# A change to a kernel

A Trainium2 kernel in raw Bass. Each change is traced through the code before it is run; then its result is given, and at the end why.

## The inputs

From the reference program:

~~~python
D_MODEL = 1024
BATCH = 1
SEQ = 512
DEPTH = 1
N_MEM = 256
FOX_HEADS = 8
FOX_HEAD_DIM = D_MODEL // 16
FOX_WIDTH = FOX_HEADS * FOX_HEAD_DIM
Q_BLOCK = 128
HGRN_HEADS = 4
HGRN_KEY_DIM = D_MODEL // 16
HGRN_VAL_DIM = D_MODEL // 16
HGRN_KEY_WIDTH = HGRN_HEADS * HGRN_KEY_DIM
HGRN_WIDTH = HGRN_HEADS * HGRN_VAL_DIM
HGRN_CHUNK = 16
CONV_CH = D_MODEL // 4
CONV_GROUPS = 4
CONV_WIDTH = 31
MIX_WIDTH = FOX_WIDTH + HGRN_WIDTH + CONV_CH
IN_SIZES = (FOX_WIDTH, FOX_WIDTH, FOX_WIDTH, FOX_HEADS,
            HGRN_KEY_WIDTH, HGRN_KEY_WIDTH, HGRN_WIDTH, HGRN_WIDTH,
            CONV_CH, CONV_CH)
IN_WIDTH = 3 * FOX_WIDTH + FOX_HEADS + 2 * HGRN_KEY_WIDTH + 2 * HGRN_WIDTH + 2 * CONV_CH
XATT_HEADS = 4
XATT_HEAD_DIM = D_MODEL // XATT_HEADS
N_GROUPS = 4
EXPERTS_PER_GROUP = 4
EXPERT_TOPK = 2
EXPERT_FF = D_MODEL // 4
EPS = 1e-6
kernel_name = "hybrid_fox_hgrn2_conformer_hmoe"
~~~

The reference program's inputs, by name, type and shape:

~~~text
x: float32 [1, 512, 1024]
mem: float32 [1, 256, 1024]
mix_norm_g: float32 [1, 1024]
w_in: float32 [1, 1024, 3080]
fox_f_bias: float32 [1, 8]
fox_norm_g: float32 [1, 512]
hgrn_lb_logits: float32 [1, 256]
hgrn_norm_g: float32 [1, 256]
conv_w: float32 [1, 31, 256]
conv_b: float32 [1, 256]
conv_norm_g: float32 [1, 256]
conv_norm_b: float32 [1, 256]
w_out: float32 [1, 1024, 1024]
xatt_norm_g: float32 [1, 1024]
mem_norm_g: float32 [1024]
w_xq: float32 [1, 1024, 1024]
w_xkv: float32 [1, 1024, 2048]
w_xo: float32 [1, 1024, 1024]
ffn_norm_g: float32 [1, 1024]
w_group: float32 [1, 1024, 4]
b_group: float32 [1, 4]
w_router: float32 [1, 1024, 16]
b_router: float32 [1, 16]
w_gate: float32 [1, 4, 4, 1024, 256]
w_up: float32 [1, 4, 4, 1024, 256]
w_down: float32 [1, 4, 4, 256, 1024]
final_norm_g: float32 [1024]
~~~

## The kernel

This version passes the check below. Parts that the changes do not touch are left out, as marked.

~~~python
from contextlib import ExitStack
import concourse.bass as bass
from concourse import mybir
F32 = mybir.dt.float32
F16 = mybir.dt.float16
BF16 = mybir.dt.bfloat16
I32 = mybir.dt.int32
U32 = mybir.dt.uint32
ALU = mybir.AluOpType
ACT = mybir.ActivationFunctionType
AX_X = mybir.AxisListType.X
P = 128
EPS = 1e-6
LOWEST = -3.0e38
D = 1024
S = 512
M = 256
FH, FD = 8, 64
FW = FH * FD
HH, HD = 4, 64
HW = HH * HD
CHUNK = 16
# ... lines 23 to 25 left out
NG, NE = 4, 4
EX = NG * NE
FF = 256
DC = D // P
ST = S // P
MT = M // P
HP = HH // 2
NCH = S // CHUNK
CPT = P // CHUNK
# ... lines 35 to 50 left out
QW = 32
NQ = P // QW
CAP = 3 * QW
NP = EX * CAP // P
# ... lines 55 to 60 stand in the diff
def done_after(p):
    g, j = divmod(p, 3)
    return [4 * g + j] + ([4 * g + 3] if j == 2 else [])
def homes(count):
    home = dict(zip(TAKEN, range(count)))
    for e, f in zip(TAKEN[count:], [f for p in range(NP) for f in done_after(p)]):
        home[e] = home[f]
    return home
def refills(count):
    waiting = TAKEN[count:]
    out = []
    for p in range(NP):
# ... lines 73 to 79 left out
def build(nc, x, mem, mix_norm_g, w_in, fox_f_bias, fox_norm_g, hgrn_lb_logits, hgrn_norm_g,
# ... lines 81 to 83 left out
    with ExitStack() as ctx:
        def sb(name, shape, dt=F32):
            return ctx.enter_context(nc.sbuf_tensor(name, shape, dt))
        def sem(name):
            return ctx.enter_context(nc.semaphore(name))
        x_sb = sb("x_sb", [P, ST, D])
        n_sb = sb("n_sb", [P, ST, D])
        hT = sb("hT", [P, DC, S])
        W = sb("W", [P, SLOTS, DC, SLOT_COLS])
        Dn = sb("Dn", [P, SLOTS, 2, D])
        A = sb("A", [P, 12288])
        states = sb("states", [P, NCH + 1, HD])
        identf = sb("identf", [P, P])
# ... lines 97 to 110 left out
        ss = sb("ss", [P, 3 * ST + MT + ST])
        rstd = sb("rstd", [P, 3 * ST + MT + ST])
        epsb = sb("epsb", [P, 1])
        IW = HW + FH
        slot2 = W[:, 2].rearrange("p c n -> p (c n)")
# ... lines 116 to 138 left out
        lfa, lfb, ones8 = (catT[0:FH, c] for c in (3, 1, 2))
# ... lines 140 to 151 left out
        nA = A[:, 0:4096].rearrange("p (t d) -> p t d", t=ST)
        junk = A[:, 5632:7680].rearrange("p (b d) -> p b d", b=2)
        xg = A[:, 0:2048].rearrange("p (b d) -> p b d", b=2)
        xgT = A[:, 2048:4096].rearrange("p (b c t) -> p b c t", b=2, c=DC)
        sg = A[:, 4096:4608].rearrange("p (b f) -> p b f", b=2)
        hid = A[:, 4608:5120].rearrange("p (b f) -> p b f", b=2)
        hidT = A[:, 5120:5632].rearrange("p (b k t) -> p b k t", b=2, k=2)
        ysb = A[:, 5632:7680].rearrange("p (b d) -> p b d", b=2)
        fgain = A[:, 7680:8704]
        room = [8704]
        def small(*shape, dt=F32, parts=P):
            n = 1
            for k in shape:
                n *= k
            at = room[0]
            room[0] += n
            ap = A[0:parts, at:at + n]
            if dt is not F32:
                ap = ap.bitcast(dt)
            names = " ".join("abc"[:len(shape)])
            return ap.rearrange(f"p ({names}) -> p {names}", **{k: m for k, m in zip("abc", shape)}) if len(shape) > 1 else ap
        logits = small(ST, NG + EX)
        beats, ties = small(ST, 4, 4), small(ST, 4, 4)
        grank, ghot, erank, ehot = small(ST, 4), small(ST, 4), small(ST, 4), small(ST, 4)
        gtop, gsum, etop, esum = small(ST), small(ST), small(ST), small(ST)
        gexp, esel, eexp = small(ST, 4), small(ST, 4), small(ST, 4)
        spread = small(ST, 4, 4)
        picked, weight = small(ST, EX), small(ST, EX)
# ... lines 180 to 185 stand in the diff
        over = small(1, dt=I32)
        ov_token = small(1, dt=U32)
        pickedb = A[:, room[0]:room[0] + 32].bitcast(BF16).rearrange("p (t e) -> p t e", t=ST)
        lgT = A[0:NG + EX, 10240:10240 + S]
        pick = A[:, 10752:11520].bitcast(F16).rearrange("p (t j r) -> p t j r", t=ST, j=4)
        rowm16 = A[:, 11520:11528].bitcast(F16).rearrange("p (t j) -> p t j", t=ST)
        tokg16 = A[:, 11528:11536].bitcast(F16).rearrange("p (t g) -> p t g", t=ST)
        srow = states[:, 17:, :].rearrange("p a b -> p (a b)")
        wgr = srow[:, 0:160].rearrange("p (c n) -> p c n", c=DC)
        rbias = srow[:, 160:180]
        ranks = srow[:, 192:320]
        before = srow[:, 320:384].bitcast(BF16)
        onesb = srow[:, 384:448].bitcast(BF16)
        lower = srow[:, 448:464].rearrange("p (i j) -> p i j", i=4)
        ebase = srow[:, 464:480]
# ... lines 201 to 212 stand in the diff
        params_in = sem("params_in")
        mem_in = sem("mem_in")
        w_in_slot = [sem(f"w_loaded{i}") for i in range(SLOTS)]
# ... lines 216 to 290 left out
        router_step = sem("router_step")
# ... lines 292 to 303 left out
        slots_done = sem("slots_done")
        n_stored = sem("n_stored")
# ... lines 306 to 308 left out
        xt_ps = sem("xt_ps")
# ... lines 310 to 313 left out
        ht_ps = sem("ht_ps")
        ht_sb = sem("ht_sb")
        y_ps = sem("y_ps")
# ... lines 317 to 322 stand in the diff
        ov_token_sb = sem("ov_token_sb")
        ov_xg = sem("ov_xg")
        ov_w = sem("ov_w")
# ... lines 326 to 333 left out
        ov_y_sb = sem("ov_y_sb")
        ov_stored = sem("ov_stored")
        fin_in = [[sem(f"fin{k}_in{t}") for k in range(2)] for t in range(ST)]
        fin_sum = sem("fin_sum")
        fin_sq = sem("fin_sq")
        fin_ms = sem("fin_ms")
# ... lines 340 to 348 stand in the diff
        KV_AT = [0, 1, 2, 4, 6, 8, 9, 10, 12, 14, 16]
        CUM_AT = {4 * p + 1 + a: 2 * p + 2 + a for p in range(FH // 2 - 1) for a in range(2)}
        def pair_end(u):
# ... lines 352 to 365 left out
        NORM0 = [0, ST, ST + MT, 2 * ST + MT]
        TURN0 = [2 * n for n in NORM0]
# ... lines 368 to 392 left out
        def parameters(sp):
# ... lines 394 to 396 left out
                row = mem_norm_g if src is None else src[0]
                k = row.shape[0] // P
                sp.dma_start(prow[r:r + k, :], row.rearrange("(c p) -> c p", p=P)).then_inc(params_in, 16)
# ... lines 400 to 405 stand in the diff
                    load_down(sp, e)
            for k in range(2):
                sp.wait_ge(*freed(12 + k))
# ... lines 409 to 413 left out
            def store_rows(t):
                sp.wait_ge(n_done, NORM0[3] + t + 1)
                sp.dma_start(n_dram[t * P:(t + 1) * P, :], nA[:, t, :]).then_inc(n_stored, 16)
# ... lines 417 to 425 left out
            sp.dma_start(fgain, final_norm_g.rearrange("(o d) -> o d", o=1).to_broadcast([P, D])).then_inc(router_in, 16)
            for p in range(NP + 1):
                if p < NP and GU_REFILL[p]:
                    sp.wait_ge(gu_ps, p + 1)
                    for e in GU_REFILL[p]:
                        load_gate_up(sp, e)
                if p >= 1:
                    if DN_REFILL[p - 1]:
# ... lines 434 to 442 stand in the diff
                with sp.Fori(0, OVER_PARTS * EX) as k:
                    e = k % EX
                    sp.dma_start(W[:, 0, :, 0:FF], wg_e[e]).then_inc(ov_w, 16)
# ... lines 446 to 452 stand in the diff
                sp.wait_ge(fin_out, t + 1)
                sp.dma_start(out[0, t * P:(t + 1) * P, :], n_sb[:, t, :]).then_inc(out_done, 16)
            sp.wait_ge(out_done, 16 * ST)
        @block.sync
        def _(sp):
            for t in range(ST):
                sp.dma_start(x_sb[:, t, :], x[0, t * P:(t + 1) * P, :]).then_inc(x_in[t], 16)
# ... lines 460 to 462 left out
            for n, (src, c0) in enumerate(LOADS):
# ... lines 464 to 476 left out
                if n == 9:
                    sp.dma_start(wgr[:, :, 0:NG], rows(w_group[0])).then_inc(router_in, 16)
                    sp.dma_start(wgr[:, :, NG:], rows(w_router[0])).then_inc(router_in, 16)
                    sp.dma_start(rbias[:, 0:NG], b_group.to_broadcast([P, NG])).then_inc(router_in, 16)
                    sp.dma_start(rbias[:, NG:], b_router.to_broadcast([P, EX])).then_inc(router_in, 16)
# ... lines 482 to 488 stand in the diff
                    pool.wait_ge(xt_ps, 2 * (p - 1))
                nc.gpsimd.indirect_dma_start(out=xg[:, p % 2, :], out_offset=None, in_=n_dram,
                                             in_offset=bass.IndirectOffsetOnAxis(ap=token_of[:, p:p + 1], axis=0)).then_inc(xg_in[p % 2], 16)
            def final_root(t):
# ... lines 493 to 501 stand in the diff
            with pool.If(pool.value_load(over[0:1, 0:1]) > 0):
                pool.wait_ge(xt_ps, 2 * NP)
                for k in range(OVER_PARTS * EX):
                    pool.wait_ge(ov_token_sb, k + 1)
# ... lines 506 to 520 stand in the diff
            for n in range(NORM0[stage], NORM0[stage] + tiles):
                pool.wait_ge(ms_done, n + 1)
                nc.gpsimd.tensor_tensor(rstd[:, n:n + 1], ss[:, n:n + 1], mhalf[:, 0:1], ALU.pow).then_inc(rstd_done, 1)
        @block.gpsimd
        def _(pool):
            nc.gpsimd.memset(identf[:, :], 0.0).then_inc(const_step, 1)
# ... lines 527 to 532 left out
            nc.gpsimd.memset(epsb[:, :], EPS).then_inc(consts, 1)
            pool.wait_ge(const_step, 6)
            for m in (identf, identb):
                nc.gpsimd.affine_select(out=m[:, :], in_=m[:, :], compare_op=ALU.not_equal, fill=1.0, base=0,
                                        pattern=[[-1, P]], channel_multiplier=1).then_inc(consts, 1)
            nc.gpsimd.affine_select(out=causal[:, :], in_=causal[:, :], compare_op=ALU.is_ge, fill=1e30, base=0,
                                    pattern=[[-1, P]], channel_multiplier=1).then_inc(consts, 1)
            nc.gpsimd.affine_select(out=chunkmask[:, :], in_=chunkmask[:, :], compare_op=ALU.is_ge, fill=0, base=0,
                                    pattern=[[1, P]], channel_multiplier=-1).then_inc(const_step, 1)
            nc.gpsimd.affine_select(out=chunkcol[:, :], in_=chunkcol[:, :], compare_op=ALU.is_ge, fill=0.0, base=0,
                                    pattern=[[-CHUNK, CPT]], channel_multiplier=1).then_inc(const_step, 1)
            nc.gpsimd.memset(scanmask[:, :].rearrange("p (n j) -> p n j", j=CHUNK)[:, :, 0:1], 0.0).then_inc(consts, 1)
            pool.wait_ge(const_step, 8)
            nc.gpsimd.affine_select(out=chunkmask[:, :], in_=chunkmask[:, :], compare_op=ALU.is_ge, fill=0, base=0,
                                    pattern=[[-CHUNK, CPT], [0, CHUNK]], channel_multiplier=1).then_inc(consts, 1)
            nc.gpsimd.affine_select(out=chunkcol[:, :], in_=chunkcol[:, :], compare_op=ALU.is_ge, fill=0.0,
                                    base=CHUNK - 1, pattern=[[CHUNK, CPT]], channel_multiplier=-1).then_inc(consts, 1)
# ... lines 550 to 573 left out
            nc.gpsimd.iota(ranks, pattern=[[1, P]], base=0, channel_multiplier=0,
                               allow_small_or_imprecise_dtypes=True).then_inc(router_const, 1)
            nc.gpsimd.iota(ranks16, pattern=[[1, P]], base=0, channel_multiplier=0,
                               allow_small_or_imprecise_dtypes=True).then_inc(router_const, 1)
            nc.gpsimd.iota(tokid, pattern=[[P, ST]], base=0, channel_multiplier=1,
                               allow_small_or_imprecise_dtypes=True).then_inc(router_const, 1)
            nc.gpsimd.iota(ebase.rearrange("p (g e) -> p g e", g=NG), pattern=[[3 * P, NG], [P, NE]], base=0, channel_multiplier=0,
                               allow_small_or_imprecise_dtypes=True).then_inc(router_step, 1)
            nc.gpsimd.iota(eover, pattern=[[P, EX]], base=NP * P - CAP - (OVER_ROWS - P), channel_multiplier=0,
                               allow_small_or_imprecise_dtypes=True).then_inc(router_step, 1)
# ... lines 584 to 590 stand in the diff
                                    pattern=[[1, P]], channel_multiplier=-1).then_inc(router_const, 1)
            nc.gpsimd.affine_select(out=lower, in_=lower, compare_op=ALU.is_gt, fill=0.0, base=0,
                                    pattern=[[1, 4], [-1, 4]], channel_multiplier=0).then_inc(router_const, 1)
            root(pool, 2, ST)
            experts_gathers(pool)
        def square(act, stage, t, src, dst):
            n = NORM0[stage] + t
            nc.scalar.activation(dst, src[:, t, :], ACT.Square, accum_out=ss[:, n:n + 1]).then_inc(sq_done, 1)
        def experts_act(act):
            for t in range(ST):
                act.wait_ge(x1_done, 8 + 2 * t + 2)
                square(act, 3, t, x_sb, junk[:, t % 2])
                for u in ([], [], [0], [1, 2, 3])[t]:
                    act.wait_ge(lgt_ps, u + 1)
                    nc.scalar.activation(lgT[:, u * P:(u + 1) * P], PS[4 + 2 * u % 4][0:NG + EX, 0:P], ACT.Copy).then_inc(lgt_sb, 1)
# ... lines 606 to 614 left out
            def turned_hid(p):
# ... lines 616 to 618 left out
                nc.scalar.activation(hidT[:, p % 2], PS[4][:, 0:2 * P].rearrange("p (k t) -> p k t", k=2), ACT.Copy).then_inc(ht_sb, 1)
            def y_half(p):
                act.wait_ge(y_ps, 2 * p + 1)
                if p >= 2:
                    act.wait_ge(y_stored[p % 2], 16 * (p // 2))
                nc.scalar.activation(ysb[:, p % 2, 0:512], PS[5][:, :], ACT.Copy).then_inc(y_act, 1)
            for p in range(NP):
                silu(p)
                if p:
                    y_half(p - 1)
                turned_hid(p)
# ... lines 630 to 650 stand in the diff
                + [("t", hqT[:, c], ACT.Copy) for c in range(2)] + [("t", hfT[:, c], ACT.Sigmoid) for c in range(2)]
                + [("hv", hv[:, t], ACT.Copy) for t in range(ST)] + [("ff", lfa[:, :], ACT.Copy)] + [("t", hgT[:, c], ACT.Silu) for c in range(2)]
                + [("q", qT[:, c], ACT.Copy) for c in range(4)] + [("t", kT[:, c], ACT.Copy) for c in range(4)]
                + [("n", v[:, t], ACT.Copy) for t in range(ST)])
        @block.scalar
        def _(act):
            for t in range(ST):
                act.wait_ge(x_in[t], 16)
                square(act, 0, t, x_sb, n_sb[:, t, :])
            def proj_evac(g0, g1):
                for g in range(g0, g1):
                    kind, dst, fn = PROJ[g]
                    act.wait_ge(proj, g + 1)
                    if kind == "hv":
                        nc.scalar.activation(fft[:, g - 8, :], PS[bank_of(g)][:, HW:IW], ACT.Copy).then_inc(ff_sb, 1)
                    if kind == "ff":
                        nc.scalar.activation(dst, PS[bank_of(g)][0:FH, :], ACT.Copy).then_inc(proj_out, 1)
                    elif kind == "q":
                        nc.scalar.activation(dst, PS[bank_of(g)][:, :], fn, scale=-(FD ** -0.5)).then_inc(proj_out, 1)
                    else:
                        w = dst.shape[-1]
                        nc.scalar.activation(dst, PS[bank_of(g)][:, 0:w], fn).then_inc(proj_out, 1)
# ... lines 673 to 689 left out
            for p in range(HP):
                act.wait_ge(kh_turned, p + 1)
                nc.scalar.activation(khtok[:, p], PS[4 + p][:, :].rearrange("p (t k) -> p t k", t=ST), ACT.Copy).then_inc(kh_out, 1)
            def ho_evac(p):
                act.wait_ge(ho_ps, p + 1)
                act.wait_ge(state_step, 1 + CPT * ST * (p + 1))
                nc.scalar.activation(hob[p], PS[6 + p][:, :], ACT.Copy).then_inc(ho_sb, 1)
            def inv_root(k, src, dst, done):
                nc.scalar.activation(dst, src, ACT.Ln, bias=epsb[:, 0:1]).then_inc(root_step, 1)
                act.wait_ge(root_step, k + 1)
                nc.scalar.activation(dst, dst, ACT.Exp, scale=-0.5).then_inc(done, 1)
# ... lines 701 to 729 left out
            def f_pt(u):
# ... lines 731 to 734 left out
                nc.scalar.activation(fpT[0][:, 0:w], PS[4][:, 0:w], ACT.Copy).then_inc(pt_act, 1)
# ... lines 736 to 741 left out
            def kv_evac(g):
# ... lines 743 to 745 left out
                dst = xkT[:, k] if k < DC else xv[:, (k - DC) % MT, 512 * ((k - DC) // MT):512 * ((k - DC) // MT) + 512]
                act.wait_ge(proj, g + 1)
                nc.scalar.activation(dst, PS[bank_of(g)][:, 0:dst.shape[-1]], ACT.Copy).then_inc(proj_out, 1)
# ... lines 749 to 765 left out
            for c in range(DC):
                g = XQ0 + c
                act.wait_ge(proj, g + 1)
                nc.scalar.activation(xqT[:, c], PS[bank_of(g)][:, :], ACT.Copy).then_inc(proj_out, 1)
            def x_exp(u):
# ... lines 771 to 774 left out
                nc.scalar.activation(xp[:, h % 2, t, :], PS[u % 2][:, 0:M], ACT.Exp, bias=fnm[:, u:u + 1],
                                     scale=(D // XH) ** -0.5, accum_out=frs[:, u:u + 1]).then_inc(xe_done, 1)
            def x_out(h):
                for n in range(2):
                    g = 2 * h + n
                    act.wait_ge(xo_ps, g + 1)
                    nc.scalar.activation(xoT[:, g], PS[6 + n][:, :], ACT.Copy).then_inc(xo_sb, 1)
# ... lines 782 to 788 left out
        def mean_square(dve, stage, t):
            n = NORM0[stage] + t
            dve.wait_ge(sq_done, n + 1)
            nc.vector.tensor_scalar(ss[:, n:n + 1], ss[:, n:n + 1], 1.0 / D, EPS, ALU.mult, ALU.add).then_inc(ms_done, 1)
# ... lines 793 to 795 left out
        def scaled(dve, stage, t, src, dst):
            n = NORM0[stage] + t
            dve.wait_ge(rstd_done, n + 1)
            nc.vector.tensor_scalar(dst[:, t, :], src[:, t, :], rstd[:, n:n + 1], None, ALU.mult).then_inc(n_done, 1)
# ... lines 800 to 807 left out
        def experts_dve(dve):
            steps = [0]
            def link(ins):
                steps[0] += 1
                ins.then_inc(route, 1)
                dve.wait_ge(route, steps[0])
# ... lines 814 to 834 left out
            nc.vector.tensor_tensor(gexp, gl, over_last(gtop, NG), ALU.subtract).then_inc(soft_in, 1)
            rank(gl, grank)
            link(nc.vector.tensor_scalar(ghot, grank, 0.0, None, ALU.is_equal))
            nc.vector.tensor_tensor(tokg16, ghot, over_last(tokid, NG), ALU.mult).then_inc(pick_done, 1)
# ... lines 839 to 841 left out
            nc.vector.tensor_tensor(eexp, esel, over_last(etop, NE), ALU.subtract).then_inc(soft_in, 1)
# ... lines 843 to 853 left out
            for t in range(ST):
                nc.vector.tensor_tensor(pick[:, t], ranks16[:, 0:CAP].rearrange("p (o r) -> p o r", o=1).to_broadcast([P, 4, CAP]),
                                        rowm16[:, t].rearrange("p (e o) -> p e o", o=1).to_broadcast([P, 4, CAP]),
                                        ALU.is_equal).then_inc(pick_done, 1)
            dve.wait_ge(token_ps, 1)
            nc.vector.tensor_copy(token_of, PS[3][:, 0:NP]).then_inc(token_done, 1)
            link(nc.vector.tensor_reduce(most, PS[2][:, 0:EX], AX_X, ALU.max))
            nc.vector.tensor_scalar(over, most, float(CAP), None, ALU.is_gt).then_inc(over_done, 1)
            def combine():
                dve.wait_ge(soft_out, 1)
                link(nc.vector.tensor_reduce(gsum, gexp, AX_X, ALU.add))
# ... lines 865 to 867 left out
                link(nc.vector.tensor_reduce(esum, eexp, AX_X, ALU.add))
                link(nc.vector.reciprocal(esum, esum))
                link(nc.vector.tensor_tensor(eexp, eexp, over_last(esum, NE), ALU.mult))
                link(nc.vector.tensor_tensor(eexp, eexp, over_last(gsum, NE), ALU.mult))
                link(nc.vector.tensor_tensor(weight.rearrange("p t (g e) -> p t g e", g=NG), across_cols(ghot),
                                             across_rows(eexp), ALU.mult))
                link(nc.vector.tensor_tensor(posm, pos, ebase.rearrange("p (o e) -> p o e", o=1).to_broadcast([P, ST, EX]), ALU.add))
                shared = [a.rearrange("p t (g e) -> p t g e", g=NG)[:, :, :, 3] for a in (pos, posm)]
                for k in range(1, CAP // QW):
                    link(nc.vector.tensor_scalar(spread[:, :, :, 0], shared[0], float(k * QW), float(P - QW), ALU.is_ge, ALU.mult))
                    link(nc.vector.tensor_tensor(shared[1], shared[1], spread[:, :, :, 0], ALU.add))
                link(nc.vector.tensor_scalar(part, pos, float(CAP), None, ALU.is_ge))
                link(nc.vector.tensor_tensor(slot, pos, eover.rearrange("p (o e) -> p o e", o=1).to_broadcast([P, ST, EX]), ALU.add))
                link(nc.vector.tensor_tensor(slot, slot, posm, ALU.subtract))
                link(nc.vector.tensor_tensor(slot, slot, part, ALU.mult))
                link(nc.vector.tensor_tensor(slot, slot, posm, ALU.add))
                for k in range(1, OVER_PARTS):
                    link(nc.vector.scalar_tensor_tensor(out=part, in0=pos, scalar=float(CAP + k * P), in1=part, op0=ALU.is_ge, op1=ALU.add))
                link(nc.vector.scalar_tensor_tensor(out=slot, in0=part, scalar=float(OVER_ROWS - P), in1=slot, op0=ALU.mult, op1=ALU.add))
# ... lines 887 to 900 stand in the diff
                    dve.wait_ge(gu_ps, p - 1)
                for k in range(2):
                    dve.wait_ge(xt_ps, 2 * p + k + 1)
# ... lines 904 to 911 left out
            def y_half(p):
                dve.wait_ge(y_ps, 2 * p + 2)
                if p >= 2:
                    dve.wait_ge(y_stored[p % 2], 16 * (p // 2))
                nc.vector.tensor_copy(ysb[:, p % 2, 512:1024], PS[6][:, :]).then_inc(y_dve, 1)
            turned_rows(0)
            for p in range(NP):
                hidden(p)
                if p + 1 < NP:
                    turned_rows(p + 1)
                if p:
# ... lines 923 to 928 stand in the diff
            with dve.If(dve.value_load(over[0:1, 0:1]) > 0):
                dve.wait_ge(gu_ps, NP)
                dve.wait_ge(ht_ps, NP)
                with dve.Fori(0, OVER_PARTS) as q:
                    nc.vector.tensor_scalar(posm, posm, -float(P), None, ALU.add).then_inc(ov_pos, 1)
                    with dve.Fori(0, EX) as e:
                        k = q * EX + e
                        dve.wait_ge(ov_pos, q + 1)
                        for t in range(ST):
                            nc.vector.tensor_scalar(ov_pick[:, t], ranks, posm[:, t, bass.ds(e, 1)], None,
                                                    ALU.is_equal).then_inc(ov_picked, 1)
# ... lines 940 to 948 left out
                        dve.wait_ge(ov_stored, 16 * k + 16)
            with dve.Else():
                pass
# ... lines 952 to 975 stand in the diff
            dve.wait_ge(half_done, 1)
            nc.vector.memset(half64[0:64, 0:64], 1.0 / 64).then_inc(half_done, 1)
            nc.vector.memset(half64[64:128, 64:128], 1.0 / 64).then_inc(half_done, 1)
            for t in range(ST + 1):
                if t < ST:
                    normed(dve, 0, t, x_sb, n_sb)
# ... lines 982 to 991 left out
            nc.vector.tensor_tensor(lbv[:, 0:2], lg, lg, ALU.subtract).then_inc(lb_step, 1)
            dve.wait_ge(lb_step, 1)
            nc.vector.tensor_tensor(lbv[:, 2:4], lbv[:, 0:2], lbv[:, 0:2], ALU.subtract).then_inc(lb_step, 1)
            dve.wait_ge(lb_step, 2)
            nc.vector.tensor_scalar(lbv[:, 4:6], lbv[:, 2:4], -1.0, 1.0, ALU.mult, ALU.add).then_inc(lb_step, 1)
# ... lines 997 to 999 left out
            def conv(c, w0, w1):
                y, a = cgT[:, c], cuT[:, c]
                for w in range(w0, w1):
                    s = w
                    r = R_CW + 2 * (CW - 1 - s) + c
                    if s == 0:
                        dve.wait_ge(conv_a, c + 1)
                        nc.vector.tensor_scalar(y, a, pc[:, r:r + 1], pc[:, R_CB + c:R_CB + c + 1], ALU.mult,
                                                ALU.add).then_inc(conv_y, 1)
                    else:
                        dve.wait_ge(conv_y, c * CW + s)
                        nc.vector.scalar_tensor_tensor(out=y[:, s:S], in0=a[:, 0:S - s], scalar=pc[:, r:r + 1],
                                                       in1=y[:, s:S], op0=ALU.mult, op1=ALU.add).then_inc(conv_y, 1)
# ... lines 1013 to 1019 left out
            for p in range(HP):
                dve.wait_ge(proj_out, 7 + p)
                nc.vector.tensor_scalar(hfT[:, p], hfT[:, p], lbv[:, 4 + p:5 + p], lbv[:, 2 + p:3 + p], ALU.mult,
                                        ALU.add).then_inc(hf_done, 1)
                dve.wait_ge(hf_done, 2 * p + 1)
                nc.vector.tensor_scalar(hk[:, p], hfT[:, p], -1.0, 1.0, ALU.mult, ALU.add).then_inc(hf_done, 1)
            for p in range(HP):
# ... lines 1027 to 1029 left out
                nc.vector.tensor_tensor_scan(hb[:, p], scanmask[:, :], hgl[:, p], 0.0, ALU.mult, ALU.add).then_inc(hb_done, 1)
                dve.wait_ge(hb_done, p + 1)
                b3 = hb[:, p].rearrange("p (n j) -> p n j", j=CHUNK)
                nc.vector.tensor_tensor(hd1[:, p].rearrange("p (n j) -> p n j", j=CHUNK), b3,
                                        b3[:, :, CHUNK // 2:CHUNK // 2 + 1].to_broadcast([P, NCH, CHUNK]),
                                        ALU.subtract).then_inc(hd_done, 1)
                nc.vector.tensor_tensor(hgl[:, p].rearrange("p (n j) -> p n j", j=CHUNK), b3,
                                        b3[:, :, CHUNK - 1:CHUNK].to_broadcast([P, NCH, CHUNK]),
# ... lines 1038 to 1044 stand in the diff
                                           op1=ALU.max).then_inc(lf_dve, 1)
            dve.wait_ge(lf_dve, 2)
            nc.vector.tensor_scalar(lfa[:, :], lfa[:, :], 0.0, None, ALU.min).then_inc(lf_dve, 1)
            dve.wait_ge(he_done, 4 * HP)
            nc.vector.memset(attm.rearrange("p a b c -> p (a b c)"), 0.0).then_inc(att_zero, 1)
            nc.vector.memset(states[:, 0, :], 0.0).then_inc(state_step, 1)
# ... lines 1051 to 1057 stand in the diff
                i = p * ST + t
                dve.wait_ge(u_done, i + 1)
                for n in range(CPT):
                    k = t * CPT + n
                    dve.wait_ge(state_step, 1 + i * CPT + n)
                    nc.vector.scalar_tensor_tensor(
                        out=states[:, k + 1, :], in0=states[:, k, :],
                        scalar=he4[:, p, k * CHUNK + CHUNK - 1:k * CHUNK + CHUNK],
                        in1=PS[2 + i % 2][:, n * HD:(n + 1) * HD], op0=ALU.mult, op1=ALU.add).then_inc(state_step, 1)
# ... lines 1067 to 1077 left out
            for c in range(2):
                dve.wait_ge(cmean, c + 1)
                nc.vector.tensor_tensor(cuT[:, c], cgT[:, c], PS[4 + c][:, :], ALU.subtract).then_inc(cdev, 1)
# ... lines 1081 to 1101 left out
            def f_scores(u, a):
# ... lines 1103 to 1110 left out
                nc.vector.tensor_tensor_reduce(fs[u % 3][a][:, 0:w], PS[2 * (u % 2) + a][:, 0:w], fcum[(2 * p + a) % 4][:, 0:w], 1.0, -LOWEST,
                                               ALU.add, ALU.min, fmx[:, k:k + 1]).then_inc(s_done, 1)
# ... lines 1113 to 1154 left out
            def residual(base, stage, r0):
                for t in range(ST + 1):
                    if t < ST:
                        for n in range(2):
                            dve.wait_ge(wout_ps, base + 2 * t + n + 1)
                            xs = x_sb[:, t, 512 * n:512 * n + 512]
                            nc.vector.tensor_tensor(xs, xs, PS[(2 * t + n) % 4][:, :], ALU.add).then_inc(x1_done, 1)
# ... lines 1162 to 1200 left out
        def turn_group(pe, stage, t, k, bank, src):
            pe.wait_ge(n_done, NORM0[stage] + t + 1)
# ... lines 1203 to 1205 left out
        def experts_pe(pe):
# ... lines 1207 to 1240 left out
            def gate_up(b, s, bank, done):
                for c in range(DC):
                    mm = nc.tensor.matmul(bank[:, :], xgT[:, b, c, :], W[:, s, c, :], start=c == 0, stop=c == DC - 1)
                mm.then_inc(done, 1)
            def gate_up_pass(p):
                b = p % 2
                for c in range(DC):
                    for q, e in enumerate(pass_experts(p)):
# ... lines 1249 to 1256 left out
            def turn_pass(p):
# ... lines 1258 to 1260 left out
                turn_rows(xg, p % 2, xt_ps)
            def down_pass(p):
                pe.wait_ge(ht_sb, p + 1)
                for e in sorted(set(pass_experts(p))):
                    down_loaded(pe, e)
                for n, left in enumerate((y_act, y_dve)):
                    if p:
                        pe.wait_ge(left, p)
                    for k in range(2):
                        for q, e in enumerate(pass_experts(p)):
                            r = slice(q * QW, (q + 1) * QW)
# ... lines 1272 to 1277 stand in the diff
                pe.wait_ge(xt_sb, 2 * p + 2)
                for e in sorted(set(pass_experts(p))):
                    gate_up_loaded(pe, e)
                gate_up_pass(p)
                if p + 1 < NP:
                    turn_pass(p + 1)
                if p:
                    down_pass(p - 1)
                pe.wait_ge(hid_done, p + 1)
# ... lines 1287 to 1292 stand in the diff
                pe.wait_ge(y_act, NP)
                pe.wait_ge(y_dve, NP)
                with pe.Fori(0, OVER_PARTS * EX) as k:
# ... lines 1296 to 1300 left out
                    turn_rows(xg, 0, ov_xt_ps)
# ... lines 1302 to 1306 left out
                    pe.wait_ge(ov_ht_sb, k + 1)
                    for n in range(2):
                        down(0, 0, n, ov_y_ps)
# ... lines 1310 to 1315 stand in the diff
                for k in range(2):
                    i = 2 * t + k
                    if i >= 4:
# ... lines 1319 to 1324 left out
            nc.tensor.transpose(PS[0][:, 0:DC], mixrow[:, :], identf[0:DC, 0:DC]).then_inc(pcol_ps, 1)
            for t in range(ST):
                turn_tile_pe(0, t, n_sb)
            pe.wait_ge(params_in, 12 * 16)
            nc.tensor.transpose(PS[1][:, 0:NR], prow[0:NR, :], identf[0:NR, 0:NR]).then_inc(pcol_ps, 1)
            pe.wait_ge(turn_sb, 2 * ST)
            pe.wait_ge(pcol, 2)
            def across(slot, col, w=P, src=None, n=S):
                src = hT if src is None else src
                def f(bank):
                    for c in range(DC):
                        lhs = W[:, slot, c, col:col + w]
                        mm = nc.tensor.matmul(bank[0:w, 0:n], lhs, src[:, c, 0:n], start=c == 0, stop=c == DC - 1)
                    return mm
                return f
            def along(slot, t, col, w, src=None):
                src = hT if src is None else src
                def f(bank):
                    for c in range(DC):
                        mm = nc.tensor.matmul(bank[:, 0:w], src[:, c, t * P:(t + 1) * P], W[:, slot, c, col:col + w],
# ... lines 1345 to 1409 left out
            def hgrn_out(p):
                pe.wait_ge(att_done, 2 * p + 2)
                pe.wait_ge(state_step, 1 + CPT * ST * (p + 1) - 1)
                bank = PS[6 + p]
# ... lines 1414 to 1437 left out
            pe.wait_ge(half_done, 3)
# ... lines 1439 to 1548 left out
            def project_some(base, n_load, src, k, chunks, first=True, last=True):
                t, n = divmod(k, 2)
                if k >= 4 and first:
                    pe.wait_ge(x1_done, base + k - 3)
# ... lines 1553 to 1649 left out
~~~

## The check

Each version is built for the chip and then run in the instruction-level simulator with its race detector on. The run must end, and the outputs must be finite and agree with the reference within bounds. A version can fail by a data race, a semaphore race, a deadlock, NaN or inf, wrong values, a read of memory that it has not written, or a refusal by the build. The simulator fills memory that was never written with NaN and refuses most reads of bytes that still belong to an earlier tile. The race detector takes semaphore waits and drains, with what follows from them, as order. Queue order serves between TensorE's matmuls and transposes, except in the row-tile case below; on another engine it does not order a compute instruction's write after an earlier compute instruction's read, whatever the distance. It also counts as data races, when nothing orders them, two engines on one PSUM bank and 32-partition quadrant, reads included; two matmuls from different row tiles of one tiling mode into one bank and quadrant; and two Pool instructions in which different Q7 cores both read or both write the same 16 partitions, the cores being counted from each operand's start partition. A wait on an engine's compute instruction covers its earlier compute instructions. Most reads of SBUF or PSUM bytes last written under another tensor's name are refused, padding included.

## Change 1, to the kernel above

~~~diff
--- before.py
+++ after.py
@@ -55,6 +55,8 @@
 TAKEN = [e for g in range(NG) for e in (4 * g, 4 * g + 3, 4 * g + 1, 4 * g + 2)]
 OVER_PARTS = -(-(S - CAP) // P)
 OVER_ROWS = EX * P
+LATE = 2
+ZERO_ROW = (NP - LATE) * P
 def pass_experts(p):
     g, j = divmod(p, 3)
     return [4 * g + j] * 3 + [4 * g + 3]
@@ -180,6 +182,9 @@
         pos, posm, slot, part = small(ST, EX), small(ST, EX), small(ST, EX), small(ST, EX)
         enot, posg = small(ST, 4), small(ST, 4)
         stop_, ssum_, w1st, w2nd = small(ST), small(ST), small(ST), small(ST)
+        late_at = small(LATE, 2, ST)
+        ov_part = small(2, ST)
+        ov_slot = small(2, ST, dt=U32)
         token_of = small(NP, dt=U32)
         slot1, slot2 = small(ST, dt=U32), small(ST, dt=U32)
         most = small(1)
@@ -201,12 +206,18 @@
         tokid = srow[:, 480:482].bitcast(F16)
         ranks16 = srow[:, 484:548].bitcast(F16)
         eover = srow[:, 548:564]
+        zero8 = srow[:, 564:572]
+        spreadT = states[:, 0:16, :].rearrange("p a b -> p (a b)").rearrange("p (l t r) -> p l t r", l=LATE, t=ST)
+        spread_w = A[:, 10240:11264].rearrange("p (l n) -> p l n", l=LATE)
+        late_tmp = A[:, 11536:12048].rearrange("p (t r) -> p t r", t=ST)
+        ov_y = xg[:, 1]
         ov_pick = hTf.bitcast(F16)[:, 0:ST * P].rearrange("p (t r) -> p t r", t=ST)
         gu_at = [W[:, k] for k in range(SLOTS)] + [n_sb[:, :, :].rearrange("p a b -> p (a b)").rearrange("p (c n) -> p c n", c=DC), hT[:, :, :]]
         ygath = W[:, 0:2].rearrange("p a b c -> p (a b c)").rearrange("p (t k d) -> p t k d", t=ST, k=2)
         n_dram = nc.dram_tensor("n_dram", (S, D), F32, kind="Internal").ap()
-        y_dram = nc.dram_tensor("y_dram", ((NP + OVER_PARTS * EX) * P, D), F32, kind="Internal").ap()
-        y_rows = y_dram.rearrange("(e p) d -> e p d", p=P)
+        y_dram = nc.dram_tensor("y_dram", (ZERO_ROW + 1 + OVER_PARTS * OVER_ROWS, D), F32, kind="Internal").ap()
+        y_rows = y_dram[0:ZERO_ROW, :].rearrange("(e p) d -> e p d", p=P)
+        ov_rows = y_dram[ZERO_ROW + 1:, :].rearrange("(e p) d -> e p d", p=P)
         PS = [ctx.enter_context(nc.psum_tensor(f"bank{i}", [P, 512], F32)) for i in range(8)]
         x_in = [sem(f"x_in{t}") for t in range(ST)]
         mix_in = sem("mix_in")
@@ -317,6 +328,8 @@
         y_act = sem("y_act")
         y_dve = sem("y_dve")
         y_stored = [sem(f"y_stored{i}") for i in range(2)]
+        late_done = sem("late_done")
+        late_ps = sem("late_ps")
         ov_pos = sem("ov_pos")
         ov_picked = sem("ov_picked")
         ov_token_ps = sem("ov_token_ps")
@@ -340,9 +353,9 @@
         fin_root = sem("fin_root")
         fin_out = sem("fin_out")
         half_done = sem("half_done")
-        ones_done = sem("ones_done")
         xs_step = sem("xs_step")
         root_step = sem("root_step")
+        LATE_BANKS = [(0, 1), (2, 3), (4, 7), (5, 6)]
         croot = [cgT[:, 0], cgT[:, 1]]
         UNITS = FH // 2 * ST
         TURN_LAG, PV_LAG = 2, 3
@@ -400,6 +413,8 @@
             sp.dma_start(prow[R_CW:NR, :], conv_w[0].rearrange("w (c p) -> (w c) p", p=P)).then_inc(params_in, 16)
             sp.dma_start(fbias[:, :], fox_f_bias[0].rearrange("(h o) -> h o", o=1)).then_inc(params_in, 16)
         def experts_loads(sp):
+            sp.wait_ge(router_step, 5)
+            sp.dma_start(y_dram[ZERO_ROW:ZERO_ROW + 1, :].rearrange("o (p n) -> (o p) n", p=P), zero8).then_inc(n_stored, 16)
             sp.wait_ge(x1_done, 8)
             for e in TAKEN[:DN_HOMES]:
                 if DN_HOME[e] % 2:
@@ -434,9 +449,10 @@
                         sp.wait_ge(y_ps, 2 * p)
                         for e in DN_REFILL[p - 1]:
                             load_down(sp, e)
-                    sp.wait_ge(y_act, p)
-                    sp.wait_ge(y_dve, p)
-                    sp.dma_start(y_rows[p - 1], ysb[:, (p - 1) % 2]).then_inc(y_stored[(p - 1) % 2], 16)
+                    if p <= NP - LATE:
+                        sp.wait_ge(y_act, p)
+                        sp.wait_ge(y_dve, p)
+                        sp.dma_start(y_rows[p - 1], ysb[:, (p - 1) % 2]).then_inc(y_stored[(p - 1) % 2], 16)
             sp.wait_ge(over_done, 1)
             with sp.If(sp.value_load(over[0:1, 0:1]) > 0):
                 sp.wait_ge(y_ps, 2 * NP)
@@ -446,7 +462,7 @@
                     sp.dma_start(W[:, 0, :, FF:2 * FF], wu_e[e]).then_inc(ov_w, 16)
                     sp.dma_start(Dn[:, 0], wd_e[e]).then_inc(ov_w, 16)
                     sp.wait_ge(ov_y_sb, 2 * k + 2)
-                    sp.dma_start(y_rows[k + NP], ysb[:, 0]).then_inc(ov_stored, 16)
+                    sp.dma_start(ov_rows[k], ov_y).then_inc(ov_stored, 16)
             with sp.Else():
                 pass
             for t in range(ST):
@@ -482,7 +498,7 @@
             experts_loads(sp)
         def experts_gathers(pool):
             root(pool, 3, ST)
-            pool.wait_ge(n_stored, 16 * ST)
+            pool.wait_ge(n_stored, 16 * (ST + 1))
             pool.wait_ge(token_done, 1)
             for p in range(NP):
                 if p >= 2:
@@ -493,9 +509,9 @@
                 pool.wait_ge(fin_ms, t + 1)
                 f = 3 * ST + MT + t
                 nc.gpsimd.tensor_tensor(rstd[:, f:f + 1], ss[:, f:f + 1], mhalf[:, 0:1], ALU.pow).then_inc(fin_root, 1)
-            def gather_rows(written):
+            def gather_rows(slots, written):
                 for t in range(ST):
-                    for k, sl in enumerate((slot1, slot2)):
+                    for k, sl in enumerate(slots):
                         nc.gpsimd.indirect_dma_start(out=ygath[:, t, k, :], out_offset=None, in_=written,
                                                      in_offset=bass.IndirectOffsetOnAxis(ap=sl[:, t:t + 1], axis=0)).then_inc(fin_in[t][k], 16)
             pool.wait_ge(over_done, 1)
@@ -506,15 +522,15 @@
                     nc.gpsimd.indirect_dma_start(out=xg[:, 0, :], out_offset=None, in_=n_dram,
                                                  in_offset=bass.IndirectOffsetOnAxis(ap=ov_token[:, 0:1], axis=0)).then_inc(ov_xg, 16)
                 pool.wait_ge(ov_stored, 16 * OVER_PARTS * EX)
-                pool.wait_ge(y_stored[0], 16 * NP // 2)
-                pool.wait_ge(y_stored[1], 16 * NP // 2)
+                pool.wait_ge(y_stored[0], 16 * (NP - LATE) // 2)
+                pool.wait_ge(y_stored[1], 16 * (NP - LATE) // 2)
+                pool.wait_ge(slots_done, 4)
+                gather_rows((ov_slot[:, 0], ov_slot[:, 1]), y_dram)
+            with pool.Else():
+                pool.wait_ge(y_stored[0], 16 * (NP - LATE) // 2)
+                pool.wait_ge(y_stored[1], 16 * (NP - LATE) // 2)
                 pool.wait_ge(slots_done, 2)
-                gather_rows(y_dram)
-            with pool.Else():
-                pool.wait_ge(y_stored[0], 16 * NP // 2)
-                pool.wait_ge(y_stored[1], 16 * NP // 2)
-                pool.wait_ge(slots_done, 2)
-                gather_rows(y_dram[0:NP * P, :])
+                gather_rows((slot1, slot2), y_dram[0:ZERO_ROW + 1, :])
             for t in range(ST):
                 final_root(t)
         def root(pool, stage, tiles):
@@ -584,7 +600,8 @@
             nc.gpsimd.memset(before, 1.0).then_inc(router_step, 1)
             nc.gpsimd.memset(lower, 1.0).then_inc(router_step, 1)
             nc.gpsimd.memset(onesb, 1.0).then_inc(router_const, 1)
-            pool.wait_ge(router_step, 4)
+            nc.gpsimd.memset(zero8, 0.0).then_inc(router_step, 1)
+            pool.wait_ge(router_step, 5)
             nc.gpsimd.iota(ebase.rearrange("p (g e) -> p g e", g=NG)[:, :, 3], pattern=[[3 * P, NG]], base=CAP, channel_multiplier=0,
                                allow_small_or_imprecise_dtypes=True).then_inc(router_const, 1)
             nc.gpsimd.affine_select(out=before, in_=before, compare_op=ALU.is_gt, fill=0.0, base=0,
@@ -630,21 +647,20 @@
             y_half(NP - 1)
             act.wait_ge(over_done, 1)
             with act.If(act.value_load(over[0:1, 0:1]) > 0):
-                act.wait_ge(y_stored[0], 16 * NP // 2)
-                act.wait_ge(y_stored[1], 16 * NP // 2)
+                act.wait_ge(xt_ps, 2 * NP)
                 with act.Fori(0, OVER_PARTS * EX) as k:
                     act.wait_ge(ov_gu, k + 1)
                     nc.scalar.activation(sg[:, 0], PS[2][:, 0:FF], ACT.Silu).then_inc(ov_silu, 1)
                     act.wait_ge(ov_ht_ps, k + 1)
                     nc.scalar.activation(hidT[:, 0], PS[4][:, 0:2 * P].rearrange("p (k t) -> p k t", k=2), ACT.Copy).then_inc(ov_ht_sb, 1)
                     act.wait_ge(ov_y_ps, 2 * k + 2)
-                    nc.scalar.activation(ysb[:, 0, 0:512], PS[5][:, :], ACT.Copy).then_inc(ov_y_sb, 1)
-                    nc.scalar.activation(ysb[:, 0, 512:1024], PS[6][:, :], ACT.Copy).then_inc(ov_y_sb, 1)
+                    nc.scalar.activation(ov_y[:, 0:512], PS[5][:, :], ACT.Copy).then_inc(ov_y_sb, 1)
+                    nc.scalar.activation(ov_y[:, 512:1024], PS[6][:, :], ACT.Copy).then_inc(ov_y_sb, 1)
                     act.wait_ge(ov_stored, 16 * k + 16)
             with act.Else():
                 pass
             for t in range(ST):
-                act.wait_ge(fin_sum, ST + t + 1)
+                act.wait_ge(fin_sum, 2 * ST + 2 * t + 2)
                 nc.scalar.activation(n_sb[:, t, :], x_sb[:, t, :], ACT.Square,
                                      accum_out=ss[:, NORM0[3] + ST + t:NORM0[3] + ST + t + 1]).then_inc(fin_sq, 1)
         PROJ = ([("t", cuT[:, c], ACT.Copy) for c in range(2)] + [("t", cgT[:, c], ACT.Sigmoid) for c in range(2)]
@@ -887,14 +903,36 @@
                 link(nc.vector.tensor_tensor(slot, slot, picked, ALU.mult))
                 link(nc.vector.tensor_reduce(stop_, slot, AX_X, ALU.max))
                 link(nc.vector.tensor_reduce(ssum_, slot, AX_X, ALU.add))
-                nc.vector.tensor_copy(slot2, stop_).then_inc(slots_done, 1)
-                nc.vector.tensor_tensor(slot1, ssum_, stop_, ALU.subtract).then_inc(slots_done, 1)
+                link(nc.vector.tensor_tensor(ssum_, ssum_, stop_, ALU.subtract))
+                for sl, at in ((slot1, ssum_), (slot2, stop_)):
+                    nc.vector.tensor_scalar(sl, at, float(ZERO_ROW), None, ALU.min).then_inc(slots_done, 1)
+                for k, at in enumerate((ssum_, stop_)):
+                    for l in range(LATE):
+                        link(nc.vector.tensor_scalar(late_at[:, l, k], at, -float(ZERO_ROW + l * P), None, ALU.add))
+                    link(nc.vector.tensor_scalar(ov_part[:, k], at, 1.0 - NP * P, None, ALU.add))
+                    link(nc.vector.scalar_tensor_tensor(out=ov_part[:, k], in0=at, scalar=float(NP * P), in1=ov_part[:, k], op0=ALU.is_ge, op1=ALU.mult))
+                    nc.vector.scalar_tensor_tensor(out=ov_slot[:, k], in0=at, scalar=float(ZERO_ROW), in1=ov_part[:, k], op0=ALU.min,
+                                                   op1=ALU.add).then_inc(slots_done, 1)
                 link(nc.vector.tensor_tensor(part, slot, over_last(stop_, EX), ALU.is_equal))
                 link(nc.vector.tensor_tensor(part, part, weight, ALU.mult))
                 link(nc.vector.tensor_reduce(w2nd, part, AX_X, ALU.add))
                 link(nc.vector.tensor_tensor(part, slot, over_last(stop_, EX), ALU.not_equal))
                 link(nc.vector.tensor_tensor(part, part, weight, ALU.mult))
                 link(nc.vector.tensor_reduce(w1st, part, AX_X, ALU.add))
+            def late_rows():
+                dve.wait_ge(slots_done, 2)
+                for l in range(LATE):
+                    if l:
+                        dve.wait_ge(late_done, (2 * ST + 1) * l)
+                    for t in range(ST):
+                        for k, w in enumerate((w1st, w2nd)):
+                            dst = spreadT[:, l, t] if k else late_tmp[:, t]
+                            nc.vector.tensor_scalar(dst, ranks, late_at[:, l, k, t:t + 1], w[:, t:t + 1], ALU.is_equal, ALU.mult).then_inc(late_done, 1)
+                    dve.wait_ge(late_done, (2 * ST + 1) * l + 2 * ST)
+                    nc.vector.tensor_tensor(spreadT[:, l], spreadT[:, l], late_tmp, ALU.add).then_inc(late_done, 1)
+            def late_turned(l):
+                dve.wait_ge(late_ps, l + 1)
+                nc.vector.tensor_copy(spread_w[:, l], PS[7][:, :]).then_inc(late_done, 1)
             gains = pc[:, R_FFN:R_FFN + DC]
             def turned_rows(p):
                 if p >= 2:
@@ -923,6 +961,10 @@
                     y_half(p - 1)
                 else:
                     combine()
+                if p == 1:
+                    late_rows()
+                if 3 <= p < 3 + LATE:
+                    late_turned(p - 3)
             y_half(NP - 1)
             link(nc.vector.scalar_tensor_tensor(out=posm, in0=picked, scalar=-4096.0, in1=pos, op0=ALU.mult, op1=ALU.add))
             link(nc.vector.tensor_scalar(posm, posm, 4096.0 - CAP + P, None, ALU.add))
@@ -952,24 +994,34 @@
             def add_row(k, t, w):
                 dve.wait_ge(fin_in[t][k], 16)
                 if k:
-                    dve.wait_ge(fin_sum, t + 1)
+                    dve.wait_ge(fin_sum, 2 * t + 1)
                 nc.vector.scalar_tensor_tensor(out=x_sb[:, t, :], in0=ygath[:, t, k, :], scalar=w[:, t:t + 1],
                                                in1=x_sb[:, t, :], op0=ALU.mult, op1=ALU.add).then_inc(fin_sum, 1)
+            def add_late(t):
+                for n in range(2):
+                    dve.wait_ge(late_ps, LATE + 2 * t + n + 1)
+                    xs = x_sb[:, t, 512 * n:512 * n + 512]
+                    nc.vector.tensor_tensor(xs, xs, PS[LATE_BANKS[t][n]][:, :], ALU.add).then_inc(fin_sum, 1)
+            def last_mean(t):
+                f = NORM0[3] + ST + t
+                dve.wait_ge(fin_sq, t + 1)
+                nc.vector.tensor_scalar(ss[:, f:f + 1], ss[:, f:f + 1], 1.0 / D, EPS, ALU.mult, ALU.add).then_inc(fin_ms, 1)
+            def last_norm(t):
+                f = NORM0[3] + ST + t
+                dve.wait_ge(fin_root, t + 1)
+                nc.vector.scalar_tensor_tensor(out=n_sb[:, t, :], in0=x_sb[:, t, :], scalar=rstd[:, f:f + 1],
+                                               in1=fgain, op0=ALU.mult, op1=ALU.mult).then_inc(fin_out, 1)
             for t in range(ST):
                 add_row(0, t, w1st)
+                add_row(1, t, w2nd)
+            dve.wait_ge(fin_sum, 2 * ST)
             dve.wait_ge(router_in, 16 * 5)
-            for t in range(ST + 2):
-                if t < ST:
-                    add_row(1, t, w2nd)
-                if 1 <= t <= ST:
-                    f = NORM0[3] + ST + t - 1
-                    dve.wait_ge(fin_sq, t)
-                    nc.vector.tensor_scalar(ss[:, f:f + 1], ss[:, f:f + 1], 1.0 / D, EPS, ALU.mult, ALU.add).then_inc(fin_ms, 1)
-                if t >= 2:
-                    u = t - 2
-                    dve.wait_ge(fin_root, u + 1)
-                    nc.vector.scalar_tensor_tensor(out=n_sb[:, u, :], in0=x_sb[:, u, :], scalar=rstd[:, NORM0[3] + ST + u:NORM0[3] + ST + u + 1],
-                                                   in1=fgain, op0=ALU.mult, op1=ALU.mult).then_inc(fin_out, 1)
+            for t in range(ST):
+                add_late(t)
+                if t:
+                    last_norm(t - 1)
+                last_mean(t)
+            last_norm(ST - 1)
         @block.vector
         def _(dve):
             nc.vector.memset(half64[:, :], 0.0).then_inc(half_done, 1)
@@ -1038,7 +1090,7 @@
                                         ALU.subtract).then_inc(hd_done, 1)
             conv_some(14)
             dve.wait_ge(proj_out, 13)
-            nc.vector.memset(ones8[:, :], 1.0).then_inc(ones_done, 1)
+            nc.vector.memset(ones8[:, :], 1.0).then_inc(half_done, 1)
             nc.vector.tensor_scalar(lfa[:, :], lfa[:, :], fbias[:, 0:1], None, ALU.add).then_inc(lf_dve, 1)
             dve.wait_ge(lf_dve, 1)
             nc.vector.scalar_tensor_tensor(out=lfb[:, :], in0=lfa[:, :], scalar=-1.0, in1=lfa[:, :], op0=ALU.mult,
@@ -1051,7 +1103,7 @@
             dve.wait_ge(lf_act, 2)
             nc.vector.tensor_tensor(lfb[:, :], lfa[:, :], lfb[:, :], ALU.subtract).then_inc(lf_dve, 1)
             dve.wait_ge(lf_dve, 4)
-            dve.wait_ge(ones_done, 1)
+            dve.wait_ge(half_done, 4)
             nc.vector.tensor_tensor_scan(lfa[:, :], ones8[:, :], lfb[:, :], 0.0, ALU.mult, ALU.add).then_inc(lf_dve, 1)
             conv_some(len(taps))
             def states_of(p, t):
@@ -1272,6 +1324,23 @@
                             mm = nc.tensor.matmul(PS[5 + n][r, :], hidT[:, p % 2, k, r], Dn[:, DN_HOME[e], k, 512 * n:512 * n + 512],
                                                   start=k == 0, stop=k == 1)
                     mm.then_inc(y_ps, 1)
+            def turn_late(l):
+                pe.wait_ge(late_done, (2 * ST + 1) * (l + 1))
+                if l:
+                    pe.wait_ge(late_done, LATE * (2 * ST + 1) + l)
+                for t in range(ST):
+                    mm = nc.tensor.transpose(PS[7][:, t * P:(t + 1) * P], spreadT[:, l, t], identf[:, :])
+                mm.then_inc(late_ps, 1)
+            def spread_late(t):
+                for n in range(2):
+                    bank = PS[LATE_BANKS[t][n]]
+                    for l in range(LATE):
+                        if l == LATE - 1:
+                            pe.wait_ge(y_act, NP)
+                            pe.wait_ge(y_dve, NP)
+                        mm = nc.tensor.matmul(bank[:, :], spread_w[:, l, t * P:(t + 1) * P], ysb[:, (NP - LATE + l) % 2, 512 * n:512 * n + 512],
+                                              start=l == 0, stop=l == LATE - 1)
+                    mm.then_inc(late_ps, 1)
             pe.wait_ge(over_done, 1)
             turn_pass(0)
             for p in range(NP):
@@ -1287,6 +1356,8 @@
                 if p:
                     pe.wait_ge(ht_sb, p)
                 turn_hidden(p % 2, ht_ps)
+                if 2 <= p < 2 + LATE:
+                    turn_late(p - 2)
             down_pass(NP - 1)
             pe.wait_ge(over_done, 1)
             with pe.If(pe.value_load(over[0:1, 0:1]) > 0):
@@ -1310,6 +1381,10 @@
                     pe.wait_ge(ov_y_sb, 2 * k + 2)
             with pe.Else():
                 pass
+            pe.wait_ge(late_done, LATE * (2 * ST + 1) + LATE)
+            pe.wait_ge(ht_sb, NP)
+            for t in range(ST):
+                spread_late(t)
         @block.tensor
         def _(pe):
             def turn_tile_pe(stage, t, src):
~~~

### Trace

1. Hunks in order.
- Constants: `LATE = 2`, `ZERO_ROW = (12-2)*128 = 1280` (CAP 96, NP 12, OVER_PARTS 4, OVER_ROWS 2048).
- New smalls `late_at`, `ov_part`, `ov_slot` in `A`.
- New views `zero8` (srow), `spreadT` (states 0:16), `spread_w` = A[10240:11264], `late_tmp` = A[11536:12048], `ov_y` = xg[:,1]; `y_dram` gets a zero row and `ov_rows`.
- Semaphores `late_done`, `late_ps` added, `ones_done` removed; `LATE_BANKS`.
- SP: zero-row store on `n_stored`; y stores for passes 0..9 only; overflow store from `ov_y`.
- Pool: `n_stored` 80, `y_stored` 80, `slots_done` 2 or 4, `zero8` memset, `router_step` 5.
- ACT: overflow path, final square waits on `fin_sum`.
- DVE: clamped slots, `late_rows`, `late_turned`, `add_late`, new tail; `ones8` on `half_done`.
- PE: `turn_late` into PS[7], `spread_late` into LATE_BANKS.

2. `half_done`. Increments on DVE: memset 1, two quadrant memsets 2 and 3, `ones8` now 4. PE's `wait_ge(half_done, 3)` could be passed at value 4, but all increments come from DVE and a wait covers earlier ones. `dve.wait_ge(half_done, 4)` names the `ones8` memset. Closed.

3. `router_step`. Pool increments: ebase iota, eover iota, before, lower, zero8 = 5. SP and Pool both wait for 5, the full total. `zero8` lies at srow 564:572, after `eover` 548:564, inside 16*64 = 1024 columns. The order of these memsets after HGRN's use of `states` lies in left-out lines 550 to 573.

4. `n_stored`. One zero-row DMA plus 4 row stores gives 80; Pool waits `16 * (ST + 1)` = 80, only met with all five landed. Zero row: 128 x 8 = 1024 elements, matches `zero8`. Any other wait on `n_stored` would sit in left-out lines.

5. Space in `A`. Smalls: 80+128+64+16+48+64+128+256+32+16 = 832, new 16+8+8 = 32, then 12+8+1+1+1 = 23; room = 8704+887 = 9591, `pickedb` to 9623, below 10240. `late_tmp` starts at 11536, where `tokg16` ends, and ends at 12048 < 12288.

6. `spread_w` overlaps `lgT` (10240:10752) and `pick` (10752:11520). Is the DVE write after their PE readers? `late_turned(l)` waits on `late_ps`, a PE increment issued after passes 0 to 2, hence after the logit and token matmuls; a wait covers earlier PE instructions. The ACT writes of `lgT` precede those PE reads. The overflow path uses `ov_pick` in hT, not `pick`. No overlap is left unordered.

7. `late_rows`. l=0: 8 writes give `late_done` 1..8, wait 8, add gives 9. l=1: `wait_ge(late_done, 9)` orders the rewrite of `late_tmp` after the add read it; writes 10..17, wait 17, add 18. Inputs `late_at`, `w1st`, `w2nd` were written through `link`. `spreadT` overwrites states[0:16], whose PE readers in `hgrn_out` precede matmuls DVE has since waited on. Closed by the chain.

8. In-combine hazards. `slot1`/`slot2` read `ssum_`, `stop_` after the linked subtract; neither is rewritten later. `ov_slot[:,0]` reads `ov_part[:,0]`; k=1 writes a different slice. `slots_done` reaches 2 after the clamps, 4 after both `ov_slot` writes, matching Pool's two waits.

9. PS[7] hand-over. PE p=2: `turn_late(0)` waits `late_done` 9, writes four transposes into PS[7], `late_ps` 1. DVE p=3 copies, `late_done` 19. PE p=3: waits 18 and 18+1 = 19, `late_ps` 2. DVE p=4: 20. Deadlock? DVE before `late_turned(0)` needs hidden(3), turned_rows(4) and y_half(2), which need PE's gate_up(3), turn_pass(4), down_pass(2), all issued before `turn_late(1)` in trip p=3. `late_rows` runs at DVE p=1, before PE needs it. No cycle. Does another user share PS[7] during the passes? Printed banks are 4 for the hidden turn, 5 and 6 for down, 2 for overflow gate-up. The banks of `gate_up_pass` and `turn_rows` are left out; the pairing (0,1) and (2,3) in LATE_BANKS leaves 7 free in the printed lines.

10. y stores. p=1..10 store passes 0..9: five per parity, 80 each; Pool waits `16 * 10 // 2` = 80. y_half(10) waits `y_stored[0]` 80, y_half(11) waits `y_stored[1]` 16*5 = 80; both reachable. Passes 10 and 11 remain in ysb[0], ysb[1].

11. `spread_late` reads. t=0,n=0,l=0 reads ysb[:,0,0:512] before the `y_act`/`y_dve` NP waits. `down_pass(11)` waited `y_act` 11 and `y_dve` 11, which name y_half(10) on both engines. l=1 waits for 12. `spread_w` is covered by `late_done` 20.

12. `spread_late` bank writes. PS[0], PS[1]: their last pass readers (turned_rows or silu/hidden of pass 11) are covered by `xt_sb` 24, `hid_done` 12 and `ht_sb` 12, whichever pair they are. PS[2], PS[3] likewise. PS[4]: `ht_sb` NP. PS[7]: `late_done` 20. PS[5], PS[6]: `y_act`, `y_dve` 12, waited at t=0. Eight groups use eight different banks, each with `start` at l=0, so DVE reading one bank never meets PE writing it. `late_ps` runs 3..10; `add_late` waits 2+2t+n+1: 3 for t=0,n=0, 10 for t=3,n=1. Matches.

13. `ygath` is W slots 0 and 1, now gathered earlier: after the stores of passes 8 and 9 and `over_done`, not 10 and 11. Are gate-up reads of W[0:2] for passes 10 and 11 finished? The wait `y_stored` 80 follows y_half(9), hence `down_pass(9)`, which PE issues in trip p=10 after `gate_up_pass(10)`. So pass 10 is covered, but `gate_up_pass(11)` comes later. Pool's gather for p=11 waits `xt_ps` 20, turn_pass(9), even earlier. Pass 11 uses experts 14 and 15. If either has its home in `gu_at` slot 0 or 1, the gather races with the matmul.

14. Homes. TAKEN = 0,3,1,2,4,7,5,6,8,11,9,10,12,15,13,14. Free order: 0,1,2,3,4,5,6,7,8,... `gu_at` has SLOTS+2 entries; the count is left out. From SBUF: W 16 KiB and Dn 8 KiB per slot, fixed part 16*3+48+8.25 = 104 KiB plus omitted tiles; SLOTS near 3 or 4. Count 5: homes 0→0, 3→1, 1→2, 2→3, 4→4; 7←0 (0), 5←1 (2), 6←2 (3), 8←3 (1), 11←4 (4), 9←5 (2), 10←6 (3), 12←7 (0), 15←8 (1), 13←9, 14←10 (3). Expert 15 sits in W[1]. Count 6: 7→5; 5←0 (0), 6←1 (2), 8←2 (3), 11←3 (1), 9←4 (4), 10←5 (0), 12←6 (2), 15←7 (5), 13←8 (3), 14←9 (4): passes 11 uses n_sb and hT, no clash. `ygath` = 8192 floats over two slots fits either. `slot2 = W[:, 2]` needs SLOTS ≥ 3; `DN_HOME[e] % 2` and `(a, 2 slots)` do not fix it. With SLOTS 4: 96+104 = 200 KiB plus identities and masks; with 3: 176 KiB. The value of SLOTS is not printed.

15. Tail. Rows give `fin_sum` 1..8 (k=1 waits 2t+1), late adds 9..16; ACT waits 8+2t+2. The ACT square writes n_sb, possibly expert 14's weights, covered through `late_ps`. Slot values: 1280..1535 clamp to the zero row and match `late_at` in 0..127; lower ones go negative and match nothing.

16. Weighing. All counts agree. The riskiest access is the early gather into W[0:2] against `gate_up_pass(11)`, not ordered by any printed line; it is harmless when six gate-up homes exist and a race when five. The extra homes n_sb and hT, and the LATE = 2 choice that exactly covers pass 10, fit the six-home layout. The forecast is a pass, with a data race as the alternative.

Verdict before the run: it passes the check (chance of passing: 57 in 100).

### Result

The version passed the check. It also gave the right result on a Trainium2 chip.

## Why change 1 passed

A near version failed with a data race:

~~~text
RaceCondition: Single-core race (core 0)
WRITE(A) without proper synchronization with prior op READ(A) which is DVE instruction #564, but this WRITE is only synchronized with DVE instructions through #563.
Prior Instruction I-2386 : DVE TensorTensor wait:S[late_done]>=8 out=[dt.float32@states_set:[[2112, 128], [1, 512]]] in=[dt.float32@states_set:[[2112, 128], [1, 512]], dt.float32@A_set+11536:[[12288, 128], [1, 512]]] op=AluOpType.add  update:S[late_done]++1
[cut]
~~~

From that version to this one (the hunks that bear on the fault; 10 others are left out):

~~~diff
--- before.py
+++ after.py
@@ -915,6 +921,8 @@
                 link(nc.vector.tensor_reduce(w1st, part, AX_X, ALU.add))
             def late_rows():
-                dve.wait_ge(slots_done, 2 + 2 * LATE)
+                dve.wait_ge(slots_done, 2)
                 for l in range(LATE):
+                    if l:
+                        dve.wait_ge(late_done, (2 * ST + 1) * l)
                     for t in range(ST):
                         for k, w in enumerate((w1st, w2nd)):
~~~

The tightest place is `late_tmp`, one scratch buffer at `A[:, 11536:12048]` that both trips of `late_rows` use. In trip l=0 VectorE issues 8 compares, raising `late_done` to 8. It waits for 8, then adds `late_tmp` into `spreadT[:, 0]`, raising it to 9. Trip l=1 starts by writing `late_tmp[:, 0]` again.

By the check's rule, queue order on VectorE does not order a write after an earlier read. The line `dve.wait_ge(late_done, (2 * ST + 1) * l)` waits for 9 and closes this.

The near version lacked that line. Its message names the add as the prior read: `wait:S[late_done]>=8`, input `A_set+11536`, DVE instruction #564. The write was synchronized only through #563, the last compare. The printed part does not name the writing instruction; it is likely the first compare of l=1. The Trainium skill (VectorE: DVE Perf Modes) measures a stale same-engine read after write, not this direction, so harm on a chip is not shown.

The other exposure is the earlier gather into `ygath` = `W[:, 0:2]`. Its `y_stored` wait of 80 follows `down_pass(9)` and so covers `gate_up_pass(10)`, but not pass 11. The clean run shows pass 11's weights are not racing there; the home count is not printed.

The trace in hindsight. Step 7 decided it: it named the wait for 9 that orders the rewrite of `late_tmp` after the add, the line the near version lacked. 

Steps 3, 4, 9 and 12 rested on left-out lines, and step 14 left the home count open between five and six; step 16 then leaned to six. The detector's clean run settles these for the path that ran: no race between the early gather and `gate_up_pass(11)`, and no clash on PS[7]. The five-home race of steps 13 and 14 is not in the passing version. Whether the overflow branch with `ov_slot` and `ov_rows` was taken is not shown, and the trace did not work out the `ov_slot` values.

To carry over. When a new VectorE loop reuses one scratch buffer across trips, check that the first write of the next trip is ordered after the instruction that last read it, by a wait on its increment or on a later one that covers it, or by an explicit drain or what follows from such waits; a wait for the count that this reader itself waited for is not enough.
